# A change to a kernel

A Trainium2 kernel in raw Bass. Each change is traced through the code before it is run; then its result is given, and at the end why.

## The inputs

From the reference program:

~~~python
D_MODEL = 1024
BATCH = 1
SEQ = 256
DEPTH = 2
CONV_DIM = D_MODEL // 2
CONV_WIDTH = 31
POOL_WINDOWS = (2, 4, 8, 16)
N_POOL_GROUPS = len(POOL_WINDOWS)
POOL_DIM = D_MODEL // 2
POOL_GROUP_DIM = POOL_DIM // N_POOL_GROUPS
POOL_GROUP_OUT = D_MODEL // N_POOL_GROUPS
IN_SPLITS = (CONV_DIM, 2 * CONV_DIM, 2 * CONV_DIM + POOL_DIM, 2 * CONV_DIM + POOL_DIM + D_MODEL)
IN_COLS = 2 * CONV_DIM + POOL_DIM + 2 * D_MODEL
D_FF = 2816
N_EXPERTS = 8
TOP_K = 2
D_FF_EXPERT = 3584
RMS_EPS = 1e-6
LN_EPS = 1e-5
kernel_name = "hybrid_conv_pool_gated_moe_trunk"
_drawn_inputs = setup_inputs
def setup_inputs(seed: int = 0) -> dict:
    key = jax.random.key(seed)
    ks = iter(jax.random.split(key, 32))
    n_dense = (DEPTH + 1) // 2
    n_moe = DEPTH // 2
    f32 = jnp.float32
    def nrm(shape, scale):
        return jax.random.normal(next(ks), shape, f32) * scale
    def gain(shape):
        return 1.0 + 0.02 * jax.random.normal(next(ks), shape, f32)
    return {
        "x": nrm((BATCH, SEQ, D_MODEL), 1.0),
        "mix_norm": gain((DEPTH, D_MODEL)),
        "w_in": nrm((DEPTH, D_MODEL, IN_COLS), D_MODEL ** -0.5),
        "conv_dw": nrm((DEPTH, CONV_WIDTH, CONV_DIM), CONV_WIDTH ** -0.5),
        "conv_dw_b": nrm((DEPTH, CONV_DIM), 0.02),
        "conv_ln_g": gain((DEPTH, CONV_DIM)),
        "conv_ln_b": nrm((DEPTH, CONV_DIM), 0.02),
        "w_conv_out": nrm((DEPTH, CONV_DIM, D_MODEL), CONV_DIM ** -0.5),
        "w_pool": nrm((DEPTH, N_POOL_GROUPS, POOL_GROUP_DIM, POOL_GROUP_OUT), POOL_GROUP_DIM ** -0.5),
        "pool_scale": gain((DEPTH, D_MODEL)),
        "w_out": nrm((DEPTH, D_MODEL, D_MODEL), D_MODEL ** -0.5),
        "ffn_norm": gain((DEPTH, D_MODEL)),
        "dense_w_gate": nrm((n_dense, D_MODEL, D_FF), D_MODEL ** -0.5),
        "dense_w_up": nrm((n_dense, D_MODEL, D_FF), D_MODEL ** -0.5),
        "dense_w_down": nrm((n_dense, D_FF, D_MODEL), D_FF ** -0.5),
        "router_w": nrm((n_moe, D_MODEL, N_EXPERTS), D_MODEL ** -0.5),
        "moe_w_gate": nrm((n_moe, N_EXPERTS, D_MODEL, D_FF_EXPERT), D_MODEL ** -0.5),
        "moe_w_up": nrm((n_moe, N_EXPERTS, D_MODEL, D_FF_EXPERT), D_MODEL ** -0.5),
        "moe_w_down": nrm((n_moe, N_EXPERTS, D_FF_EXPERT, D_MODEL), D_FF_EXPERT ** -0.5),
        "final_norm": gain((D_MODEL,)),
    }
def setup_inputs(seed=0):
    import zlib
    import numpy as np
    out = dict(_drawn_inputs(seed))
    spreads = {}
    factors = {}
    for name, (base, spread) in spreads.items():
        noise = np.random.default_rng([zlib.crc32(name.encode()), seed]).standard_normal(out[name].shape)
        drawn = base * np.exp(spread * noise) if base else spread * noise
        out[name] = __import__('jax').numpy.asarray(drawn.astype(out[name].dtype))
    for name, factor in factors.items():
        out[name] = (out[name] * factor).astype(out[name].dtype)
    return out
~~~

## The kernel

This version passes the check below. Parts that the changes do not touch are left out, as marked.

~~~python
from contextlib import ExitStack
import numpy as np
import concourse.bass as bass
from concourse import mybir
ALU = mybir.AluOpType
ACT = mybir.ActivationFunctionType
AX_X = mybir.AxisListType.X
F32 = mybir.dt.float32
F32R = mybir.dt.float32r
I32 = mybir.dt.int32
P = 128
UNIT = 2048
# ... lines 13 to 27 left out
def trunk_kernel(nc, x, mix_norm, w_in, conv_dw, conv_dw_b, conv_ln_g, conv_ln_b, w_conv_out, w_pool, pool_scale,
                 w_out, ffn_norm, dense_w_gate, dense_w_up, dense_w_down, router_w, moe_w_gate, moe_w_up,
                 moe_w_down, final_norm, out):
    _, S, D = x.shape
# ... lines 32 to 35 left out
    E, _, FE = moe_w_gate.shape[1:]
# ... lines 37 to 39 left out
    N = 512
# ... lines 41 to 75 left out
        both = w[:, 0:2 * CD].rearrange("(k p) (s n) -> p k s n", p=P, s=2)
# ... lines 77 to 145 left out
    with ExitStack() as ctx:
# ... lines 147 to 157 left out
        xs = sb("xs", [P, TB, D])
# ... lines 159 to 175 left out
        ident = sb("ident", [P, P])
# ... lines 177 to 192 left out
        before = carve(P)
# ... lines 194 to 199 left out
        earlier = carve(E, E)
# ... lines 201 to 225 left out
        bank = [ctx.enter_context(nc.psum_tensor(f"bank{i}", [P, N], F32)) for i in range(8)]
# ... lines 227 to 251 left out
        y_hi_ready, y_ready = sem("y_hi_ready"), sem("y_ready")
# ... lines 253 to 281 left out
        R_LOW, R_HIGH, R_X0, R_X1 = MIX1.following()
        R_X = R_X0 + R_X1
        assert R_LOW == (0, 1) and R_HIGH == (4, 5) and set(R_X) == {2, 3, 6, 7}
# ... lines 285 to 293 left out
        def _(sp):
            seen = Seen(PER_ITEM)
            def load(n, unit):
                blocks, width, source = unit[:3]
                slot, _, before = where(n, seen.item is not None)
# ... lines 299 to 319 left out
            def load_x(h):
                half = slice(h * N, (h + 1) * N)
                sp.dma_start(xs[:, :, half], x[0].rearrange("(b p) d -> p b d", p=P)[:, :, half]).then_inc(x_landed[h], 16)
# ... lines 323 to 342 left out
            for b in range(TB):
                sp.wait_ge(result_ready, b + 1)
                sp.dma_start(out[0, b * P:(b + 1) * P, :], xs[:, b, :]).then_inc(out_stored, 16)
            sp.wait_ge(out_stored, 16 * TB)
        @block.gpsimd
        def _(pool):
# ... lines 349 to 354 left out
            step(pool.memset(ident[:, :], 0.0))
            step(pool.affine_select(out=ident[:, :], in_=ident[:, :], compare_op=ALU.not_equal, fill=1.0, base=0,
# ... lines 357 to 365 left out
            for g, w in enumerate(WINDOWS):
# ... lines 367 to 370 left out
                for band, cols in ((band_0, P + REACH), (band_1, P)):
# ... lines 372 to 375 left out
                    step(pool.tensor_tensor(band[:, g, 0:P], band[:, g, 0:P], ident[:, :], ALU.subtract))
# ... lines 377 to 393 left out
            for l in range(L):
# ... lines 395 to 410 left out
                for _ in range(2 if l == 0 else 1):
# ... lines 412 to 436 left out
        def _(act):
            seen = Seen(PER_ITEM)
            unit = [0]
            def split_to(n):
                while unit[0] < n:
                    u = unit[0]
                    slot, landed, _ = where(u, seen.item is not None)
# ... lines 444 to 451 left out
            def sum_of_squares(b):
                act.activation(junk, xs[:, b, :], ACT.Square, accum_out=small[:, b:b + 1]).then_inc(sumsq_ready, 1)
# ... lines 454 to 628 left out
            for b in range(TB):
                act.activation(xn_hi[:, b, :], xs[:, b, :], ACT.Copy, scale=rstd(b)).then_inc(xn_hi_ready, 1)
# ... lines 631 to 681 left out
            for b in range(TB):
                act.wait_ge(scatter_added, seen.at(scatter_added, 2 * (b + 1)))
                act.activation(junk, xs[:, b, :], ACT.Square, accum_out=small[:, b:b + 1]).then_inc(sumsq_ready, 1)
                act.wait_ge(sumsq_ready, seen.next(sumsq_ready))
        @block.vector
        def _(dve):
# ... lines 688 to 694 left out
            def split_to(n):
                while unit[0] < n:
# ... lines 697 to 699 left out
                    slot, _, _ = where(u, seen.item is not None)
# ... lines 701 to 748 left out
            def add_to_x(h, banks, finished):
                finished()
                for b in range(TB):
                    part = xs[:, b, h * N:(h + 1) * N]
# ... lines 753 to 932 left out
            def xn_rest(b):
                dve.wait_ge(xn_hi_ready, seen.next(xn_hi_ready))
                return dve.scalar_tensor_tensor(xn_lo[:, b, :], xs[:, b, :], rstd(b), xn_hi[:, b, :].bitcast(F32), ALU.mult,
# ... lines 936 to 996 left out
            def add_scattered(b, column, banks):
                for h in range(2):
                    dve.wait_ge(scatter_done, seen.next(scatter_done))
                    part = xs[:, b, h * N:(h + 1) * N]
# ... lines 1001 to 1044 left out
            for b in range(TB):
                dve.wait_ge(rstd_ready, seen.next(rstd_ready))
                dve.scalar_tensor_tensor(xs[:, b, :], xs[:, b, :], rstd(b), row_gain[:, :], ALU.mult,
                                         ALU.mult).then_inc(result_ready, 1)
        @block.tensor
        def _(pe):
# ... lines 1051 to 1102 left out
            def transpose_half(source, banks, h):
                for k in range(4 * h, 4 * h + 4):
                    for b in range(TB):
                        last = nc.tensor.transpose(bank[banks[k // 2]][:, (k % 2) * S + b * P:(k % 2) * S + (b + 1) * P],
                                                   source[:, b, k * P:(k + 1) * P], ident[:, :])
                    if k % 2:
                        last.then_inc(xT_done, 1)
            def transpose_x(banks, h):
                pe.wait_ge(x_ready, seen.next(x_ready, TB))
                transpose_half(xs, banks, h)
            def transpose_loaded(h):
                pe.wait_ge(x_landed[h], 16)
                for k in range(4 * h, 4 * h + 4):
                    for b in range(TB):
                        last = nc.tensor.transpose(spread_blocks(k)[:, b * P:(b + 1) * P], xs[:, b, k * P:(k + 1) * P], ident[:, :])
                    last.then_inc(first_xT_done, 1)
            def transpose_u(i, banks):
                pe.wait_ge(u_ready, seen.next(u_ready, TB))
                for c in (2 * i, 2 * i + 1):
                    for b in range(TB):
                        last = nc.tensor.transpose(bank[banks[i]][:, (c % 2) * S + b * P:(c % 2) * S + (b + 1) * P],
                                                   tokA[:, b, c * P:(c + 1) * P], ident[:, :])
# ... lines 1125 to 1159 left out
                        if c % 2 == 0:
                            pe.wait_ge(centred_sq, seen.next(centred_sq))
                        last = nc.tensor.matmul(bank[M.var][:, 0:S], mean_w[:, :], sq[:, c * S:(c + 1) * S], start=c == 0, stop=c == CC - 1)
                    last.then_inc(var_done, 1)
                pe.wait_ge(gates_ready, seen.next(gates_ready, TB))
                slab(U + 12, hT_hi, hT_lo, low, between=statistics)
                pe.wait_ge(lo_ready, seen.at(lo_ready, pieces(U + 15)))
                pe.wait_ge(dT_ready, seen.next(dT_ready, 2))
                s = (U + 14) % SPLIT
                for b in reversed(range(TB)):
                    for g in range(GROUPS):
                        a = slice(g * S + b * P, g * S + (b + 1) * P)
                        w = slice(g * GO, (g + 1) * GO)
                        last = product(bank[M.yp[b][g // 2]][:, (g % 2) * GO:(g % 2 + 1) * GO], dT_hi[:, a], dT_lo[:, a],
                                       w_hi[:, s, w], w_lo[:, s, w], True, True)
                last.then_inc(unit_used, 1)
                cols = lambda t: (lambda k, b: t[:, k * S + b * P:k * S + (b + 1) * P])
                turned = lambda t: (lambda k, b: t(k)[:, b * P:(b + 1) * P])
                def transpose_merged(h):
                    pe.wait_ge(merged_ready, seen.next(merged_ready, TB))
                    transpose_half(gate_c, M.merged, h)
                column_rows(U + 15, 0, cols(cT_hi), cols(cT_lo), M.yc[0], True, True, fresh=cT_ready)
                pe.wait_ge(gates_ready, seen.next(gates_ready, TB))
                column_rows(U + 16, 0, cols(cT_hi), cols(cT_lo), M.yc[1], True, True, amid=lambda: transpose_merged(0))
                column_rows(U + 17, 0, turned(mT_hi), turned(mT_lo), M.out[0], True, False, fresh=hT_ready)
                transpose_merged(1)
                column_rows(U + 18, 0, turned(mT_hi), turned(mT_lo), M.out[1], True, False)
                column_rows(U + 19, 4, turned(mT_hi), turned(mT_lo), M.out[0], False, True, fresh=hT_ready)
                column_rows(U + 20, 4, turned(mT_hi), turned(mT_lo), M.out[1], False, True, amid=next_left)
            def hidden_transposes(blocks, n, banks):
                for b in range(blocks):
                    pe.wait_ge(act_ready, seen.next(act_ready))
                    for f in range(n):
                        last = nc.tensor.transpose(bank[banks[b]][:, f * P:(f + 1) * P], tokP[:, b, f * P:(f + 1) * P], ident[:, :])
                    last.then_inc(actT_landed, 1)
            hidden = lambda t: (lambda f, b: t[:, b, f, :])
            pe.wait_ge(vecs_landed, 16 * 5)
            pe.wait_ge(consts_ready, 1)
            nc.tensor.transpose(bank[MIX0.low[0]][:, 0:56], vec_rows[0:56, :], ident[0:56, 0:56]).then_inc(vecT_done, 1)
            pe.wait_ge(vecs_ready, 1)
            transpose_loaded(0)
            def first_right():
                transpose_loaded(1)
                pe.wait_ge(taps_landed, 16 * L)
                for i in range(L):
                    nc.tensor.transpose(bank[MIX0.high[i]][:, 0:124], tap_rows[0:124, i, :], ident[0:124, 0:124]).then_inc(tapsT_done, 1)
            mixer(0, 0, MIX0, first_right, lambda: transpose_x(DENSE.x, 0))
            U = MIXER
            low, high = whole(DENSE.low), whole(DENSE.high)
            down = [(DENSE.out[0][b], DENSE.out[1][b]) for b in range(TB)]
            for c in range(DC + 1):
                g = U + max(0, 6 * c - 2)
                if c:
                    pe.wait_ge(silu_ready, seen.at(silu_ready, TB * c))
                slab(g, hT_hi, hT_lo, low, fresh=None if c else hT_ready, amid=None if c else lambda: transpose_x(DENSE.x, 1),
                     between=(lambda: hidden_transposes(TB, 4, DENSE.high)) if c else None)
                if c < DC:
                    if c:
                        pe.wait_ge(actT_ready, seen.next(actT_ready, TB))
                    slab(g + 2, hT_hi, hT_lo, high)
                    if c:
                        rows(g + 4, 2, hidden(act_hi), hidden(act_lo), down, c == 1, False)
            pe.wait_ge(actT_ready, seen.next(actT_ready, TB))
            column_rows(U + 30, 0, hidden(act_hi), hidden(act_lo), DENSE.out[0], False, False)
            hidden_transposes(TB, 2, DENSE.high)
            def last_rows(h):
                s = (U + 32) % SPLIT
                for b in range(TB):
                    for kk in range(2):
                        w = slice(kk * D + h * N, kk * D + (h + 1) * N)
                        last = product(bank[DENSE.out[h][b]][:, :], late_hi[:, b, kk, :], late_lo[:, b, kk, :],
                                       w_hi[:, s, w], w_lo[:, s, w], False, kk == 1)
                    if h == 1 and b == 0:
                        transpose_x(MIX1.x, 0)
                return last
            def last_left_rows():
                pe.wait_ge(actT_ready, seen.next(actT_ready, TB))
                pe.wait_ge(lo_ready, seen.at(lo_ready, pieces(U + 33)))
                last_rows(0).then_inc(left_done, 1)
            column_rows(U + 31, 0, hidden(act_hi), hidden(act_lo), DENSE.out[1], False, False, amid=last_left_rows, after=4)
# ... lines 1240 to 1245 stand in the diff
                    transpose_x(R_X, 1)
                if k % 4 < 2:
                    pe.wait_ge(routerT_act, seen.next(routerT_act))
                else:
                    pe.wait_ge(routerT_dve, seen.next(routerT_dve))
                last = nc.tensor.matmul(bank[0][0:E, 0:S], rw[:, k, :], hT[:, k, :], start=k == 0, stop=k == KD - 1)
            last.then_inc(logitsT_done, 1)
            pe.wait_ge(logT_ready, 1)
# ... lines 1254 to 1259 stand in the diff
            mask = route[:, MASK, :, :]
            nc.tensor.matmul(bank[3][:, 0:TB * E], before[:, :], mask.rearrange("p b e -> p (b e)"), start=True, stop=False)
            nc.tensor.matmul(bank[3][:, E:2 * E], ones[:, :], mask[:, 0, :], start=False, stop=True).then_inc(rank_done, 1)
            nc.tensor.matmul(bank[2][:, 0:E], ones[:, :], mask[:, 0, :], start=True, stop=False)
            nc.tensor.matmul(bank[2][:, 0:E], ones[:, :], mask[:, 1, :], start=False, stop=True).then_inc(total_done, 1)
            def gather():
                pe.wait_ge(onehot_ready, seen.next(onehot_ready))
                for h in range(2):
                    for b in range(TB):
                        for part in (xn_hi, xn_lo):
                            last = nc.tensor.matmul(bank[6 + h][:, :], onehot[:, b, :], part[:, b, h * N:(h + 1) * N],
                                                    start=b == 0 and part is xn_hi, stop=b == TB - 1 and part is xn_lo)
                    last.then_inc(gather_done, 1)
            def gathered_transposes():
                for h in range(2):
                    pe.wait_ge(rows_ready, seen.next(rows_ready))
                    for k in range(4):
                        last = nc.tensor.transpose(bank[6 + h][:, k * P:(k + 1) * P], tok_rows[:, (4 * h + k) * P:(4 * h + k + 1) * P],
                                                   ident[:, :])
                    last.then_inc(tokT_landed, 1)
            def spread_transposes():
                for b in range(TB):
                    last = nc.tensor.transpose(bank[3][:, b * P:(b + 1) * P], onehot[:, b, :].bitcast(F32), ident[:, :])
                last.then_inc(spreadT_landed, 1)
            def scatter(b, banks, after=False):
                for h in range(2):
                    if b == 0:
                        pe.wait_ge(y_ready, seen.next(y_ready))
                    elif after:
                        pe.wait_ge(scatter_added, seen.next(scatter_added))
                    part = slice(h * N, (h + 1) * N)
# ... lines 1291 to 1298 stand in the diff
                    g = U0 + max(0, 6 * c - 2)
                    if c:
                        pe.wait_ge(silu_ready, seen.at(silu_ready, dense_silu + c))
                    slab(g, tokT_hi, tokT_lo, low[:1], fresh=tokT_ready if c == 0 else None,
                         between=(lambda: hidden_transposes(1, 4, (2,))) if c else None)
                    slab(g + 2, tokT_hi, tokT_lo, low[1:])
                    if c == 1:
                        scatter(0, (6, 7))
                    if c == 2:
                        spread_transposes()
                    if c == 4:
                        pe.wait_ge(scatter_added, seen.next(scatter_added, 2))
                        pe.wait_ge(spreadT_ready, seen.next(spreadT_ready))
                        gather()
                    if c == 5:
                        gathered_transposes()
                    if c:
                        pe.wait_ge(actT_ready, seen.next(actT_ready))
                        rows(g + 4, 2, hidden(act_hi), hidden(act_lo), [(4, 5)], c == 1, False,
                             between=(lambda: hidden_transposes(1, 4, (2,))) if c == FC - 1 else None)
                    if c == 1:
                        scatter(1, (6, 7), after=True)
                pe.wait_ge(actT_ready, seen.next(actT_ready))
                rows(U0 + UI - 2, 2, lambda f, b: act_hi[:, 1, f, :], lambda f, b: act_lo[:, 1, f, :], [(4, 5)], False, True)
            run_items(pe, seen, [0], item)
            scatter(0, (6, 7))
            scatter(1, (0, 1))
_INS = ["x", "mix_norm", "w_in", "conv_dw", "conv_dw_b", "conv_ln_g", "conv_ln_b", "w_conv_out", "w_pool", "pool_scale",
        "w_out", "ffn_norm", "dense_w_gate", "dense_w_up", "dense_w_down", "router_w", "moe_w_gate", "moe_w_up",
        "moe_w_down", "final_norm"]
_OUTS = [((1, 256, 1024), "float32")]
def kernel(**inputs):
    import numpy as _np
    import concourse.bacc as _bacc
    from concourse import mybir as _mybir
    from concourse.bass_utils import run_bass_kernel_spmd as _run
    nc = _bacc.Bacc("TRN2", target_bir_lowering=False, num_devices=1)
    arrays, args = {}, []
    for name in _INS:
        a = _np.ascontiguousarray(inputs[name])
        arrays[f"in_{name}_dram"] = a
        args.append(nc.dram_tensor(f"in_{name}_dram", a.shape, _mybir.dt.from_np(a.dtype), kind="ExternalInput").ap())
    for i, (shape, dtype) in enumerate(_OUTS):
        dt = _mybir.dt.from_np(_np.dtype(dtype))
        args.append(nc.dram_tensor(f"out_{i}_dram", shape, dt, kind="ExternalOutput").ap())
    trunk_kernel(nc, *args)
    r = _run(nc, [arrays], core_ids=[0])
    return r.results[0]["out_0_dram"]
~~~

## The check

Each version is built for the chip and then run in the instruction-level simulator with its race detector on. The run must end, and the outputs must be finite and agree with the reference within bounds. A version can fail by a data race, a semaphore race, a deadlock, NaN or inf, wrong values, a read of memory that it has not written, or a refusal by the build. The simulator fills memory that was never written with NaN and refuses most reads of bytes that still belong to an earlier tile.

## Change 1, to the kernel above

~~~diff
--- before.py
+++ after.py
@@ -1240,6 +1240,9 @@
             last_rows(1).then_inc(unit_used, 1)
             mixer(1, MIXER + 33, MIX1, lambda: transpose_x(MIX1.x, 1), lambda: transpose_x(R_X, 0))
             low = whole(R_LOW)
+            def idle_products(n):
+                for _ in range(n):
+                    nc.tensor.matmul(bank[R_HIGH[1]][:, :], ident[:, :], xs[:, 0, 0:N], start=True, stop=True)
             pe.wait_ge(rw_landed, 16)
             for k in range(KD):
                 if k == KD // 2:
@@ -1254,6 +1257,7 @@
             for b in range(TB):
                 last = nc.tensor.transpose(bank[1][:, b * E:(b + 1) * E], logT[:, b * P:(b + 1) * P], ident[0:E, 0:E])
             last.then_inc(logits_done, 1)
+            idle_products(2)
             pe.wait_ge(consts_ready, 3)
             pe.wait_ge(mask_ready, seen.next(mask_ready))
             MASK = 4
@@ -1291,8 +1295,11 @@
                     nc.tensor.matmul(bank[banks[h]][:, :], spreadT[:, b, :], y_hi[:, part], start=True, stop=False)
                     nc.tensor.matmul(bank[banks[h]][:, :], spreadT[:, b, :], y_lo[:, part], start=False,
                                      stop=True).then_inc(scatter_done, 1)
+            idle_products(2)
             gather()
+            idle_products(1)
             gathered_transposes()
+            idle_products(5)
             dense_silu = TB * (DC + 1)
             def item(i):
                 for c in range(FC):
~~~

### Trace

1. The diff, hunk by hunk.
   - Hunk 1 defines `idle_products(n)`. It issues n matmuls into `bank[R_HIGH[1]][:, :]`, with stationary `ident[:, :]`, moving `xs[:, 0, 0:N]`, and `start=True, stop=True`. It has no semaphore.
   - Hunk 2 calls it with 2, after the logits transposes and before `pe.wait_ge(consts_ready, 3)`.
   - Hunk 3 calls it with 2 before `gather()`, 1 between `gather()` and `gathered_transposes()`, and 5 after that, before `item` is defined and run.

2. Operands. `assert R_LOW == (0, 1) and R_HIGH == (4, 5)` makes the target bank 5. Every bank is `[P, N]` F32 with N = 512, which is 2048 bytes, one whole bank. `ident` is `[P, P]`, declared without a visible dtype in its allocation. It serves as the transposes' operand beside the same `xs`, and `xs[:, 0, 0:N]` is 128 partitions by 512 columns. K = 128, M = 128 and N = 512 are all within limits. The output is in PSUM and both inputs are in SBUF. The router's `nc.tensor.matmul(bank[0][0:E, 0:S], rw[:, k, :], hT[:, k, :], ...)` has the same call form.

3. Are the input bytes written? `ident` is built by GpSimd, and the PE passed `pe.wait_ge(consts_ready, 1)` before its first transpose through `ident`. `xs[:, 0, 0:512]` is half 0 of block 0. Its last update before the router is the mixer's `add_to_x`, and `transpose_x(R_X, 0)` waits `x_ready` for TB more before transposing that same half. The idle products come later on the PE queue, so those values are visible to them.

4. Does anything rewrite `xs[:, 0, 0:512]` while an idle product reads it? The next printed writer is `add_scattered`, which first does `dve.wait_ge(scatter_done, ...)`. The first `scatter_done` increment comes from `scatter(0, (6, 7))` at c = 1 inside `item`. All ten idle products (2 + 2 + 1 + 5) are issued before `run_items`. The Trainium skill's TensorE page states that matmuls start and end in program order, so that increment cannot precede the end of the tenth idle product. ACT's `xn_hi` and sum-of-squares passes and DVE's `xn_rest` only read `xs`. The final scaling by `row_gain` is after the scatters. This closes for all ten.

5. Can an earlier reader of bank 5 still be running at the first idle product? Its contents come from mixer 1. The bank assignment of MIX1 is left out, so take the latest possible case, an `out[1]` bank. Its reader is `add_to_x(1, ...)`, which ends in `x_ready`. At k == KD // 2 = 4 the PE runs `transpose_x(R_X, 1)`, which waits for that. After it come `routerT_act`, `routerT_dve` and `logT_ready`, produced by engines with in-order queues, so earlier mixer evacuations lie behind them. The x transposes being evacuated then sit in 2, 3, 6 and 7, by the assert. No bank 5 read is shown outstanding.

6. Does the routing phase keep anything in bank 5? The printed PE writes are logitsT in bank 0, logits in 1, ranks in 3, totals in 2, and gather and its transposes in 6 and 7. `start=True` clears bits only in bank 5, as the PSUM page's zero region gives. The open groups in 6 and 7 are closed before `idle_products(1)`, and would be in other banks anyway.

7. Does leftover data reach the result? In the item, c = 0 uses banks 0 and 1 through `low[:1]` and `low[1:]`. At c = 1, `rows(..., [(4, 5)], c == 1, False)` has its start argument true, so bank 5 restarts. Trips c = 2 up to the last accumulate, and the trailing `rows(..., False, True)` closes the group. No idle product lies inside `item`, so even with several items a trip such as c = 4 is never disturbed. DVE's evacuation code for (4, 5) is left out; the PE produces that result only after every idle product.

8. Do the counts move? The idle products neither increment nor wait, and `seen` is untouched. `last` is set inside `gather` and `gathered_transposes` by their own matmuls, and `last.then_inc(logits_done, 1)` precedes the first call. No wait gains or loses an increment, so there is no new cycle. The first call merely runs while DVE computes the mask, reading bank 1 and not 5.

9. Weighing. The extra work is discarded output in an idle bank. The riskiest access is the first write of bank 5, against mixer 1's last evacuation; the `x_ready` wait in `transpose_x(R_X, 1)` closes it. The restart at c == 1 closes the value question. The residual doubt is the omitted bank map and DVE item code. The forecast is a pass.

Verdict before the run: it passes the check (chance of passing: 91 in 100).

### Result

The version failed with a data race.

~~~text
PsumBankConflict: PSUM bank conflict (core 0): Activation READ(bank5) and the earlier PE WRITE(bank5) both use PSUM bank 5, partitions 0-31, and nothing orders them: the earlier instruction is PE instruction #2039 and engine Activation is only synchronized with PE instructions through #2034.
Prior Instruction I-6794 :  PE Matmult out=[dt.float32@bank5_set:[[512, 128], [1, 512]]] in=[dt.float32@xs_set:[[2048, 128], [1, 512]], dt.float32@ident_set:[[128, 128], [1, 128]]] start_tensor_calc=True stop_tensor_calc=True tile_size=(128, 128) tile_position=(0, 0) 
Current Instruction I-2022 : ACT Activation out=[dt.float32r@y_hi_set+512:[[1024, 128], [1, 512]]] in=[dt.float32@bank5_set:[[512, 128], [1, 512]], 0, 1, 0] func=ActivationFunctionType.Copy  update:S[y_hi_ready]++1
~~~

## Trying a fix

The message names an ACT `Copy` that reads bank 5 into the second half of `y_hi` and increments `y_hi_ready`. The PE write is #2039, an idle product. ACT is ordered only behind PE work through #2034. Five products follow `gathered_transposes()` with no increment, so #2035 to #2039 fit them and #2034 fits the last transpose, which increments `tokT_landed`.

`scatter(0, (6, 7))` at c == 1 precedes the current item's finished rows, so it needs `y` from the preceding item. Likely ACT therefore copies banks 4 and 5 at an item's start, even for the first item. Trace step 7 assumed a read only after the PE's new result.

The products need a bank with no such reader. Bank 0 is free after `logT_ready`; its next printed user is the c == 0 slab. Changing the one target covers all ten products and keeps their places.

~~~diff
--- before.py
+++ after.py
@@ -1243,5 +1243,5 @@
             def idle_products(n):
                 for _ in range(n):
-                    nc.tensor.matmul(bank[R_HIGH[1]][:, :], ident[:, :], xs[:, 0, 0:N], start=True, stop=True)
+                    nc.tensor.matmul(bank[R_LOW[0]][:, :], ident[:, :], xs[:, 0, 0:N], start=True, stop=True)
             pe.wait_ge(rw_landed, 16)
             for k in range(KD):
~~~

Bank 5 again holds what it held before the change when ACT copies it. The first product on bank 0 follows `pe.wait_ge(logT_ready, 1)`, so the evacuation of logitsT is behind it; logits sit in bank 1. The c == 0 slab follows all ten products on the PE queue and its consumers wait for it. No count changes. The risk is a left-out second reader of bank 0 after `logT_ready`, or another early read in the item. A pass is likely. Chance of passing: 89 in 100.

The patched version passed the check.

The run confirms that bank 5 was the fault and that bank 0 is clean under this check; the patched version was not run on a chip. The patch cures the race, adds no wait and keeps all ten products in place. That ScalarE's early copy serves a preceding item, and that bank 0 is free, were inferred across left-out lines. Issuing the last five before `gathered_transposes()` is another likely place, untried.

## Why change 1 failed

The deciding rule is the Trainium skill's PSUM page: a TensorE write and a ScalarE read of one bank × quadrant must not overlap. Before the change, no PE write to bank 5 is printed between the mixer and the item's `rows`, so ScalarE's early read had nothing to meet. On a chip an overlap raises `PSUM_COLLISION` and mostly gives the reader wrong data, so the fault can do harm there too (not run).

The trace in hindsight. Step 7 went wrong: "the PE produces that result only after every idle product". It assumed without checking that the first reader of bank 5 in the item consumes that item's own `rows` output. The place of `scatter(0, (6, 7))` in the printed code, and the two scatters after `run_items`, spoke against that.

Step 6 listed only PE writes in the routing phase, so it missed a reader of leftovers. Step 5 looked only at readers before the idle products. Step 8 recorded that the products increment nothing, but did not ask which later increment covers the last five: the preceding one is `tokT_landed`, issued ahead of them.

Step 9 consequently named the wrong riskiest access. Its "discarded output in an idle bank" is false too: ScalarE copies bank 5 into `y_hi`, and the restart at c == 1 stands after `scatter(0, (6, 7))`, whose `y_hi` is already copied by then, so it does not close the value question. Steps 7 and 9 also took the evacuation of (4, 5) to be DVE code, while the reader in the message is ScalarE. The input checks in steps 3 and 4 are not contradicted by the result.

To carry over. When unsignalled matmuls are added before a software-pipelined loop, look for every reader of the target bank on another engine, including one in the first trip that reads the bank as a previous trip's result. Each must either be ordered behind those matmuls, for instance by a wait on an increment that the last of them or a later matmul, transpose or drain of the PE makes, or be finished before they start, with the PE ordered behind it.
